# A change to a kernel

A Trainium2 kernel in raw Bass. Each change is traced through the code before it is run; then its result is given, and at the end why.

## The inputs

From the reference program:

~~~python
D_MODEL = 1024
BATCH = 1
SEQ = 512
DEPTH = 2
MLA_HEADS = 8
MLA_Q_LORA = 256
MLA_KV_LORA = 128
MLA_NOPE = 64
MLA_ROPE = 32
MLA_V = 64
MLA_WIDTH = MLA_HEADS * MLA_V
DIFF_HEADS = 4
DIFF_HEAD_DIM = 64
DIFF_WIDTH = DIFF_HEADS * 2 * DIFF_HEAD_DIM
DIFF_ROT = DIFF_HEAD_DIM // 4
ROPE_THETA = 500000.0
Q_BLOCK = 128
DEEPNORM_ALPHA = (2 * DEPTH) ** 0.25
DEEPNORM_BETA = (8 * DEPTH) ** -0.25
LN_EPS = 1e-5
RMS_EPS = 1e-6
IN_SPLITS = (MLA_Q_LORA, MLA_KV_LORA, MLA_ROPE, MLA_WIDTH,
             DIFF_WIDTH, DIFF_WIDTH, DIFF_WIDTH, DIFF_WIDTH, 2 * D_MODEL)
IN_COLS = sum(IN_SPLITS)
SSM_WIDTH = 512
SSM_GROUP = 16
SSM_GROUPS = SSM_WIDTH // SSM_GROUP
SSM_STATE = 64
LOG_DT_MIN = math.log(1e-3)
LOG_DT_MAX = math.log(1e-1)
ATTN_HEADS = 8
HEAD_DIM = 64
ATTN_WIDTH = ATTN_HEADS * HEAD_DIM
D_FF = 2816
FFN_RES = 0.5
N_SUB = 3
IN_WIDTH = SSM_WIDTH + 3 * ATTN_WIDTH + ATTN_HEADS + 2 * D_MODEL
_drawn_inputs = setup_inputs
def setup_inputs(seed=0):
    out = dict(first_inputs(seed))
    for name, value in second_inputs(seed + 1).items():
        if name != "x":
            out[name + "_2"] = value
    return out
def setup_inputs(seed=0):
    import zlib
    import numpy as np
    out = dict(_drawn_inputs(seed))
    spreads = {}
    factors = {'g_q': 8.0,
     'w_q_up': 3.417,
     'g_kv': 8.0,
     'w_kv_up': 3.075,
     'diff_lambda': 2.829,
     'g_diff': 8.0,
     'w_branch_a': 3.06,
     'b_merge': 8.0,
     'mod_b_2': 2.9,
     'norm_pre_2': 4.306,
     'norm_post_2': 5.621,
     'ssm_a_re_2': 200.0,
     'ssm_a_im_2': 65.64,
     'ssm_log_dt_2': 80.832,
     'ssm_b_re_2': 118.52,
     'ssm_b_im_2': 114.736,
     'ssm_c_re_2': 126.632,
     'ssm_c_im_2': 125.856}
    for name, (base, spread) in spreads.items():
        noise = np.random.default_rng([zlib.crc32(name.encode()), seed]).standard_normal(out[name].shape)
        drawn = base * np.exp(spread * noise) if base else spread * noise
        out[name] = __import__('jax').numpy.asarray(drawn.astype(out[name].dtype))
    for name, factor in factors.items():
        out[name] = (out[name] * factor).astype(out[name].dtype)
    return out
~~~

## The kernel

This version passes the check below. Parts that the changes do not touch are left out, as marked.

~~~python
import math
import numpy as np
import concourse.bass as bass
from concourse import mybir
from contextlib import ExitStack
F32 = mybir.dt.float32
F32R = mybir.dt.float32r
ALU = mybir.AluOpType
ACT = mybir.ActivationFunctionType
AX = mybir.AxisListType
P = 128
D = 1024
T = 512
DEPTH = 2
KT = D // P
TT = T // P
HA, QL, KVL, NOPE, ROPE, VH = 8, 256, 128, 64, 32, 64
# ... lines 18 to 26 left out
C_KR = QL + KVL
C_GA = C_KR + ROPE
C_QD = C_GA + AW
C_KD = C_QD + DW
C_VD = C_KD + DW
C_GB = C_VD + DW
C_G = C_GB + DW
RING = 4
BLK = 1024
SW, SG, SN, SP_ = 512, 16, 16, 64
NG = SW // SG
# ... lines 38 to 45 left out
CH = 8
NC = T // CH
# ... lines 48 to 56 left out
def rotary_table(rot, places, offsets):
    half = rot // 2
# ... lines 59 to 68 left out
def constants():
    ca, sa, ra = rotary_table(ROPE, P, [NOPE])
    cd, sd, rd = rotary_table(ROT, P, [0, DH])
    mask = np.where(np.arange(P)[None, :] <= np.arange(P)[:, None], 0.0, -1e30).astype(np.float32)
# ... lines 73 to 79 left out
class Ring:
    def __init__(self, raw, hi, lo):
        self.raw, self.hi, self.lo = raw, hi, lo
    def signals(self, sem):
        own = Ring(self.raw, self.hi, self.lo)
        own.load = [sem(f"w_load{s}") for s in range(RING)]
        own.hi_done, own.lo_done, own.used = sem("w_hi_done"), sem("w_lo_done"), sem("w_used")
# ... lines 87 to 92 left out
        self.x_ready = self.sem("x_split")
# ... lines 94 to 96 left out
def fetch(sp, ring, n, s, src):
# ... lines 98 to 100 left out
    dst = ring.raw[s][:, 0:k * c].rearrange("p (k c) -> p k c", k=k)
# ... lines 102 to 120 left out
def values(nc, pe, ring, b0, xh, xl, out, after=None):
# ... lines 122 to 142 left out
        last = nc.tensor.matmul(out[r, 0:P], weight, x[:, g * P:(g + 1) * P], start=start, stop=stop)
# ... lines 144 to 147 left out
        last = nc.tensor.matmul(out[:, g * P:(g + 1) * P], one_row, r, start=True, stop=True)
# ... lines 149 to 151 left out
        last = nc.tensor.matmul(out[:, t * P:(t + 1) * P], r[:, t:t + 1].broadcast_to([P, P]), ident, start=True, stop=True)
    return last
def first_block(nc, block, mem, consts, own, prev, after, bank, xT, xh, xl, l, w_in, g_q, w_q_up, g_kv, w_kv_up,
                diff_lambda, g_diff, w_branch_a, w_branch_b, b_merge, w_out, ln_gamma, ln_beta,
                lam_dram, c, mod_w, mod_cols, x_dram, tables, big):
    ident, rot_a, rot_d, rope_dram, ones, eps = consts
# ... lines 158 to 179 left out
    SG = mem("SG", [P, 2 * TT, T], F32)
# ... lines 181 to 232 left out
    B_QD, B_KD, B_UP, B_VD, B_GA, B_GB, B_F = 4, 8, 12, 16, 20, 24, 28
# ... lines 234 to 257 left out
    per = {B_VD: 2, B_VD + 1: 2, B_VD + 2: 2, B_VD + 3: 3, B_GA: 3, B_GA + 1: 2, B_GA + 2: 2}
# ... lines 259 to 264 left out
    FIRST_CH, HALF = 16, 8
# ... lines 266 to 270 left out
    before = [max((d for d in range(i) if slot_of[d] is not None and slot_of[d] == slot_of[i]), default=-1) for i in range(NCH)]
    load_at, at = [], 0
    for i in range(NCH):
# ... lines 274 to 276 left out
        first = B_VD + 2 if i < 3 else B_VD + 9 if i < FIRST_CH else B_GB + 8
        at = max(at, first if before[i] < 0 else chunk_at[before[i]] + 9)
# ... lines 279 to 289 left out
    def hold(label, b):
        turn[label] = (b, used[b])
        used[b] += 1
# ... lines 293 to 301 left out
    for label, b in (("sum_lat", 4), ("rkr", 6), ("root_q", 5), ("root_kv", 7)):
# ... lines 303 to 348 left out
    for i, label in enumerate(order):
# ... lines 350 to 356 left out
    for i, label in enumerate(order):
# ... lines 358 to 360 left out
    for label, b in ((("mod", NGR - 5), 4), (("mod", NGR - 4), 5), (("out", 4), 6), (("mod", NGR - 3), 7), (("out", 5), 4),
                     (("mod", NGR - 2), 5), (("out", 6), 6), (("out", 7), 7), (("mod", NGR - 1), 4), ("near", 0), ("mean", 1), ("square", 2),
                     ("rstd", 3), ("moved", 5)):
        hold(label, b)
    own.used, own.end, own.spreads, own.s_spread = used, B_END, 2 + HD, s_spread
# ... lines 366 to 368 left out
    def free(pe, label):
        b, k = turn[label]
        if k:
            pe.wait_ge(evac[b], k)
        elif prev is not None:
            pe.wait_ge(prev.evac[b], prev.used[b])
        return bank[b]
    def held(label):
        return bank[turn[label][0]]
    def read(ins, label):
        return ins.then_inc(evac[turn[label][0]], 1)
    def wait_read(eng, label):
        b, k = turn[label]
        eng.wait_ge(evac[b], k + 1)
# ... lines 383 to 391 left out
    def _(sp):
        def source(n):
            if n < B_UP:
                first = ([0, P, 2 * P, C_KR - NOPE] + [C_QD + m * P for m in range(4)] + [C_KD + m * P for m in range(4)])[n]
# ... lines 396 to 402 left out
            kind, m = filler(n)
            ap, first = {"ga": (w, C_GA), "gb": (w, C_GB), "g1": (w, C_G), "g2": (w, C_G + D),
                         "ba": (wba, 0), "bb": (wbb, 0), "out": (wo, 0)}[kind]
            return ap[:, :, first + m * P:first + (m + 1) * P]
        def modulation(i):
            slot, first = slot_of[i], i // 4 * 512
# ... lines 409 to 423 left out
        def half(h):
# ... lines 425 to 431 left out
        if prev is None:
            sp.dma_start(tables[:, :], big[:, :]).then_inc(s_tab, 16)
            for i in range(4):
                part = slice(i * 256, i * 256 + 256)
# ... lines 436 to 475 left out
    def _(pe):
# ... lines 477 to 519 left out
        def swap(i, src, rot, rows=slice(0, P)):
# ... lines 521 to 579 left out
        def fill(n):
            kind, m = filler(n)
# ... lines 582 to 731 left out
    def _(act):
# ... lines 733 to 735 left out
        def copy(dst, label, src, scale=1.0):
# ... lines 737 to 758 left out
        for q, dst, b0, scale in (("qd", QD, B_QD, DH ** -0.5), ("kd", KD, B_KD, 1.0)):
# ... lines 760 to 817 left out
        def root_of(h):
            act.wait_ge(s_sums, 3 + h)
            nc.scalar.activation(head_r[:, 4 * h:4 * h + 4], held(("sumd", h))[:, 0:4], ACT.Sqrt, bias=eps[:, 1:2]).then_inc(s_std, 1)
        def gate(n):
            kind, m = filler(n)
            act.wait_ge(ring.used, n + 1)
            if kind == "gb":
                nc.scalar.activation(SG[:, 4 + m, :], held((kind, m))[:, :], ACT.Tanh, scale=0.5).then_inc(s_th, 1)
# ... lines 826 to 870 left out
        nc.scalar.activation(lstd[:, :], lvar[:, :], ACT.Sqrt, bias=eps[:, 2:3]).then_inc(s_std, 1)
        for m in range(KT):
            act.wait_ge(s_norm, m + 1)
            nc.scalar.activation(xT[:, m, :], xT[:, m, :], ACT.Identity, bias=vcol[:, V_LB + m:V_LB + m + 1]).then_inc(s_final, 1)
            if after is not None:
                act.wait_ge(s_final, m + 1)
                nc.scalar.activation(xh[:, m, :], xT[:, m, :], ACT.Copy).then_inc(s_high, 1)
# ... lines 878 to 880 left out
    def _(dve):
# ... lines 882 to 927 left out
        for i, label in enumerate(("root_q", "root_q", "root_kv")):
# ... lines 929 to 1035 left out
        def taken(n):
            kind, m = filler(n)
# ... lines 1038 to 1060 left out
        for t in range(4):
            wait_read(dve, ("o", t))
            split_dve(nc, dve, step, YAh[:, t, :], YAl[:, t, :], SG[:, t, :]).then_inc(s_ya, 1)
# ... lines 1064 to 1160 left out
        def low_next(m):
            if after is not None:
                dve.wait_ge(s_high, m + 1)
                V.tensor_tensor(xl[:, m, :], xT[:, m, :], xh[:, m, :].bitcast(F32), ALU.subtract).then_inc(after.x_ready, 1)
# ... lines 1165 to 1181 left out
SECOND_SIGNALS = (
    "vectors_in", "vectors_turned", "modulation", "h_split", "square", "square_taken", "y_scaled", "y_square",
    "y_cross", "mean_ready", "root_ready", "root_spread", "tanh", "hidden", "m_in", "gate_out0",
    "gate_out1", "gate_in0", "gate_in1", "y_sum", "dve_step", "tables", "pre_std", "post_ready", "scaled", "new_mean",
    "h_high", "y_added", "out_turned", "out_written")
# ... lines 1187 to 1193 stand in the diff
    def __init__(self, nc, ctx, ring, tag, layer, mixer):
        Signals.__init__(self, nc, ctx, ring, tag)
        self.s = {x: self.sem(x) for x in SECOND_SIGNALS}
        self.s.update(mixer)
        self.since = {x: n * layer for x, n in MIXER_SIGNALS.items()}
        self.bank_used = None
# ... lines 1200 to 1206 stand in the diff
    GP = NG // 2
    V_MB, V_NP, V_NQ, V_FB, NV = 0, 72, 96, 120, 121
    vrow = mem("vrow2", [P, P], F32)
# ... lines 1210 to 1213 left out
    prow = mem("prow", [P, P], F32)
    pcol = mem("pcol", [P, 3, GP], F32)
    ldt = mem("ldt", [P, 2], F32)
# ... lines 1217 to 1238 left out
    mem.at = big
# ... lines 1240 to 1242 left out
    Cr, Ci = mem("Cr", [P, GP, 9, SG], F32), mem("Ci", [P, GP, 9, SG], F32)
    Kn = mem("Kn", [P, CH, P], F32)
    Btr, Bti = mem("Btr", [P, GP, P], F32), mem("Bti", [P, GP, P], F32)
    Mt = mem("Mt", [P, NG, P], F32)
# ... lines 1247 to 1252 left out
        return dict(over="vcol2", skip=64 * i) if i < 8 else dict(over="ones", skip=64 * i)
    small = {x: mem(x, [P, GP], mybir.dt.int32 if x == "ki" else F32, **home(x)) for x in places}
    small.update((x, mem(x, [P, GP], F32)) for x in ("rho", "u_r", "u_i", "v_r", "v_i"))
# ... lines 1256 to 1258 left out
    mem.at = big
    fwide = mem("fwide", [P, KT, P], F32, over="VT")
    fwh, fwl = mem("fwh", [P, KT, P], F32R, over="Kn"), mem("fwl", [P, KT, P], F32R, over="VT", skip=4 * KT * P)
    half = 4 * GP * NC
    T1r, T1i = mem("T1r", [P, GP, P], F32, over="Mt"), mem("T1i", [P, GP, P], F32, over="Mt", skip=4 * GP * P)
    ct = [mem(f"ct{i}", [P, GP, CH, SG], F32, over=x) for i, x in enumerate(("Btr", "Bti"))]
    ccol = mem("ccol", [P, 2, GP, SG], F32, over="Mt")
    crow = mem("crow", [P, 2, 4, 2, SP_], F32, over="Mt", skip=4096)
    z1, z2 = (mem(x, [P, GP, NC // 2], F32, over="Mt", skip=8192 + i * half // 2) for i, x in enumerate(("z1", "z2")))
    tt_ = [mem(f"tt{i}", [P, GP, P], F32, over="Btr", skip=i * 4 * GP * P) for i in range(2)]
    U = mem("U", [P, NG, NC], F32, over="us")
# ... lines 1270 to 1276 stand in the diff
    gtv = gt[:, :, :].rearrange("p t (c s) -> p t s c", s=CH)
    stg = [mem(f"stg{i}", [P, T], F32, over=x) for i, x in enumerate(("Br", "rstd"))]
    gr = [mem(f"gr{i}", [P, T], F32, over="us", skip=4 * T * i) for i in range(4)]
    PTr = [mem(f"PT2{i}", [P, TT, P], F32, over="Btr", skip=half + i * 16 * P) for i in range(2)]
    oh, ol = mem("oh", [P, 4, T], F32R, over="Cr"), mem("ol", [P, 4, T], F32R, over="Ci")
    MH, ML = mem("MH2", [P, KT, T], F32R, over="QT2"), mem("ML2", [P, KT, T], F32R, over="Mt")
# ... lines 1283 to 1287 left out
    def hold(label, b):
        turn[label] = (b, used[b])
        used[b] += 1
# ... lines 1291 to 1301 left out
    for label, b in (("sq0", 7), ("ysq0", 6), ("ycr0", 5), ("post0", 4), ("pre1", 7)):
# ... lines 1303 to 1325 left out
        hold(("g", f), f % 4 if f < NFA - 2 else f - NFA + 8)
    NI = HF * TT
    NS = NI // 2
# ... lines 1329 to 1341 stand in the diff
    for m in range(KT):
        for i, x in enumerate(("zv", "zg", "ab")):
            hold((x, m), 3 * (m % 2) + i)
    for m in range(KT):
        hold(("mo", m), m % 4)
    for label, b in (("sq1", 7), ("ysq1", 6), ("ycr1", 5), ("post1", 4), ("pre2", 7)):
# ... lines 1348 to 1357 left out
        for label, b in (("sq2", 7), ("ysq2", 6), ("ycr2", 5), ("post2", 4), ("pre3", 7)):
            hold(label, b)
    own.bank_used = used
# ... lines 1361 to 1368 left out
    def free(pe, label):
        b, k = turn[label]
        if k:
            pe.wait_ge(evac[b], k)
        elif prev is not None:
            pe.wait_ge(prev.evac[b], prev.bank_used[b])
        return bank[b]
    def held(label):
        return bank[turn[label][0]]
    def read(ins, label):
        return ins.then_inc(evac[turn[label][0]], 1)
    def wait_read(eng, label):
        b, k = turn[label]
        eng.wait_ge(evac[b], k + 1)
# ... lines 1383 to 1401 left out
    fin = [ffn_w_in[bass.ds(l, 1), i].rearrange("a (k p) c -> p (a k) c", p=P) for i in range(2)]
    fout = [ffn_w_out[bass.ds(l, 1), i].rearrange("a (k p) c -> p (a k) c", p=P) for i in range(2)]
    def rows(ap, layer):
        if len(ap.shape) == 3:
            return ap[bass.ds(layer, 1)].rearrange("a i (k c) -> (a i k) c", c=P)
        return ap[bass.ds(layer, 1)].rearrange("a (k c) -> (a k) c", c=P)
    @block.sync
    def _(sp):
        def parameters():
            sp.dma_start(prow[0:GP, :], a_re[bass.ds(l, 1)].rearrange("a (g h) p -> (a g) (h p)", h=2)).then_inc(s["params_in"], 16)
            sp.dma_start(prow[GP:2 * GP, :], a_im[bass.ds(l, 1)].rearrange("a (g h) p -> (a g) (h p)", h=2)).then_inc(s["params_in"], 16)
            sp.dma_start(ldt[2 * GP:3 * GP, :], log_dt[bass.ds(l, 1)].rearrange("a (g h) -> (a g) h", h=2)).then_inc(s["params_in"], 16)
            for dst, ap in ((Br, b_re), (Bi, b_im)):
                sp.dma_start(dst[:, :, :], ap[bass.ds(l, 1)].rearrange("a (g h) p n -> (h p) (a g) n", h=2)).then_inc(s["params_in"], 16)
            with nc.allow_non_contiguous_dma(reason="eight columns and eight numbers"):
                sp.dma_start(fw[:, :, :], mix[:, :, M_F:M_F + HF]).then_inc(s["params_in"], 16)
            for a in range(4):
                own = ssm_d[bass.ds(l, 1)].rearrange("a (q j h m) -> a q j h m", q=2, j=CH, h=2)[:, a % 2, :, a // 2, :]
                sp.dma_start(dmat[32 * a:32 * a + SG, :, :], own.broadcast_to([SG, CH, SG])).then_inc(s["params_in"], 16)
        def ffn(sub):
            def hidden(i):
                for b in range(4):
                    col = i * (2 * P) + (b // 2 * P + b % 2 * FF)
                    cols = bass.ds(col, P) if not isinstance(i, int) else slice(col, col + P)
# ... lines 1426 to 1459 left out
        for i, ap in enumerate((c_re, c_im)):
            for d in range(2):
                sp.dma_start(crow[:, i, :, d, :], ap[bass.ds(l, 1)].rearrange("a (t g) m p -> (g m) (a t) p", t=4)).then_inc(s["c_rows"], 16)
# ... lines 1463 to 1466 left out
        sp.dma_start(u_dram.rearrange("(t p) c -> p t c", p=P), us[:, :, :, :].rearrange("p t s c -> p t (s c)")).then_inc(s["u_out"], 16)
        for b in range(4):
            fetch(sp, ring, B_V + b, b, mix[:, 2 * b:2 * b + 2, M_V:M_V + SW])
        sp.wait_ge(s["u_out"], since["u_out"] + 16)
        uv = u_dram.rearrange("(g n) (s c) -> n s g c", n=SG, s=CH)
        for t in range(CH):
            sp.dma_start(U[t * SG:(t + 1) * SG, :, :], uv[:, t, :, :]).then_inc(s["u_in"], 16)
        def taps(*steps):
            for t in steps:
                for a in range(4):
                    to = Mt[t * SG:(t + 1) * SG, :, 0:(CH - t) * SG].rearrange("p (q j h) c -> p q j h c", q=2, h=2)[:, a % 2, :, a // 2, :]
                    sp.dma_start(to, Kn[32 * a:32 * a + SG, :, t * SG:P]).then_inc(s["m_in"], 16)
        for f in range(10):
            gate(f)
        sp.wait_ge(s["m_cleared"], since["m_cleared"] + 1)
        sp.wait_ge(s["skip_added"], since["skip_added"] + 4)
        for i in range(4):
            taps(2 * i, 2 * i + 1)
            gate(10 + i)
        for f in (14, 15):
# ... lines 1487 to 1498 stand in the diff
            sp.wait_ge(*kept(f))
        for m in range(2, KT):
# ... lines 1501 to 1507 left out
            for v in range(2):
                sp.dma_start(gr[m % 2 * 2 + v][:, :], g_dram[2 * (KT - 1 - m) + v]).then_inc(s[f"gate_in{m % 2}"], 16)
# ... lines 1510 to 1522 left out
    def _(pool):
# ... lines 1524 to 1535 left out
        nc.gpsimd.memset(Mt[:, :, :].rearrange("p g c -> p (g c)"), 0.0).then_inc(s["m_cleared"], 1)
# ... lines 1537 to 1540 left out
    def _(pe):
# ... lines 1542 to 1544 left out
        def product(out, n, b, kt, x, x_lo, wait=None, off=0, k0=0, total=None, at=0):
            wh, wl = weights(n, b)
            total = total or kt
            for k in range(kt):
                if wait is not None:
                    pe.wait_ge(wait, at + k0 + k + 1)
# ... lines 1551 to 1554 left out
        def products(labels, n0, x, x_lo, at, banks=None):
            banks = banks or [free(pe, label) for label in labels]
            order = [(k, b) for k in range(KT - 2) for b in range(4)] + [(k, b) for b in range(4) for k in (KT - 2, KT - 1)]
            for k, b in order:
                if b == 0:
                    pe.wait_ge(s["h_split"], at + k + 1)
# ... lines 1561 to 1599 left out
        def turn_vectors(label, to):
            pe.wait_ge(to["vectors_in"], 64)
            nc.tensor.transpose(free(pe, label)[:, 0:NV], vrow[0:NV, :], ident[0:NV, 0:NV]).then_inc(to["vectors_turned"], 1)
        if prev is None:
            turn_vectors("vec", s)
        def ffn(sub):
# ... lines 1606 to 1620 left out
            for m in range(KT):
                pe.wait_ge(evac[m % 2], m // 2 + turn[f"out{sub}"][m % 2])
                for b in range(4):
                    n = 4 * m + (B_OF[sub] + b)
                    if sub == m == 0 and b == 2:
                        pe.wait_ge(s["dt_spread"], since["dt_spread"] + 1)
                        out = free(pe, "prow")
                        nc.tensor.transpose(out[:, 0:3 * GP], prow[0:3 * GP, :], ident[0:3 * GP, 0:3 * GP]).then_inc(s["vectors_turned"], 1)
# ... lines 1629 to 1636 left out
        pe.wait_ge(s["c_rows"], since["c_rows"] + 64)
        for i, label in enumerate(("crow_r", "crow_i")):
# ... lines 1639 to 1645 left out
        pe.wait_ge(s["f_split"], since["f_split"] + 1)
# ... lines 1647 to 1665 left out
        for i in range(2):
            out = free(pe, ("kt", i))
            for j in range(4 * i, 4 * i + 4):
                o = out[:, j % 4 * P:(j % 4 + 1) * P]
                for a in (0, 2, 1, 3):
                    gp, h = a % 2 * 8 + j, a // 2
                    r, to = slice(h * SP_, h * SP_ + SP_), slice(32 * a, 32 * a + 32)
# ... lines 1673 to 1677 left out
        for i in range(8):
            src = (T1r, T1i)[i // 4]
# ... lines 1680 to 1689 left out
        for part, label in ((Btr, "xr"), (Bti, "xi")):
            for i in range(2):
                out = free(pe, (label, i))
                for g8 in range(8):
                    gp = 8 * i + g8
                    for h in range(2):
                        r = slice(h * SP_, (h + 1) * SP_)
                        last = nc.tensor.matmul(out[r, g8 * NC:(g8 + 1) * NC], part[:, gp, r], U[:, 2 * gp + h, :], start=True, stop=True)
                last.then_inc(s["injected"], 1)
        for f in range(3, NFA - 1):
            gate(f)
        pe.wait_ge(s["cum_ready"], since["cum_ready"] + 1)
        for t in range(4):
            wait_read(pe, ("q", t))
# ... lines 1704 to 1716 left out
                nc.tensor.matmul(out[side][:, q * P:n], ident_r[:, :], mask_r[:, :], start=False, stop=True).then_inc(s["scores"], 1)
        def y_product(i):
            if i == 0:
# ... lines 1720 to 1733 stand in the diff
            out = free(pe, ("t", j))
            for k in range(q + 1):
                last = nc.tensor.transpose(out[:, k * P:(k + 1) * P], PX[j % 4][:, k * P:(k + 1) * P], ident[:, :])
# ... lines 1737 to 1749 left out
                        ins.then_inc(s["attended"], 1)
        scores(0)
        scores(1)
# ... lines 1753 to 1765 stand in the diff
            n = B_MG + 2 * m
            if m == 0:
                pe.wait_ge(s["z_split"], since["z_split"] + 4)
# ... lines 1769 to 1773 left out
        for m in range(KT):
            product(free(pe, ("mo", m)), B_MO + m, m % 4, KT, MH, ML, wait=s["merged"] if m == 0 else None, at=since["merged"]).then_inc(ring.used, 1)
        exit_norm(1)
        ffn(1)
        if after is None:
            for k in range(KT):
                pe.wait_ge(s["y_sum"], 8 * 2 + k + 1)
                to = free(pe, ("out", k))
# ... lines 1782 to 1785 left out
    def _(act):
# ... lines 1787 to 1798 left out
        def sqrt_table():
            nc.scalar.activation(warm[:, :], eps[:, 0:1], ACT.Sqrt).then_inc(s["tables"], 1)
        def take_y(i, m, src):
# ... lines 1802 to 1806 left out
            nc.scalar.activation(y[:, m, :], src, ACT.Identity, scale=post_s[:, i, m:m + 1]).then_inc(s["y_scaled"], 1)
            if i < EXITS:
                nc.scalar.activation((tot["ysq"] if into else ysq[m % 2])[:, :], src, ACT.Square, scale=post_s[:, i, m:m + 1]).then_inc(s["y_square"], 1)
# ... lines 1810 to 1812 left out
        def exit_norm(i):
            act.wait_ge(s["mean_ready"], i + 2 - E0)
            root(post_r, f"sq{i}")
            if i < EXITS:
                act.wait_ge(s["new_mean"], i + 1)
                nc.scalar.activation(pre_r, ms[:, :], ACT.Sqrt, bias=eps[:, 0:1]).then_inc(s["pre_std"], 1)
        def shift(i, k):
            to, at = stage(i)
            if k < KT - 1:
                act.wait_ge(to["scaled"], 7 * at + k + 1)
            else:
                wait_read(act, f"pre{i}")
            nc.scalar.activation(xh[:, k, :], th[k % 2][:, :], ACT.Identity, bias=modc[:, at, 0, k:k + 1]).then_inc(to["h_high"], 1)
# ... lines 1826 to 1828 left out
        def fetch_vectors(layer, to):
            for a, ap in ((V_MB, rows(mod_b, layer)), (V_NP, rows(norm_pre, layer)), (V_NQ, rows(norm_post, layer))):
                act.dma_start(vrow[a:a + ap.shape[0], :], ap).then_inc(to["vectors_in"], 16)
            act.dma_start(vrow[V_FB:V_FB + 1, :].rearrange("a (x h) -> a x h", h=HF),
                          forget_b[bass.ds(layer, 1)][:, None, :].broadcast_to([1, P // HF, HF])).then_inc(to["vectors_in"], 16)
        if prev is None:
            fetch_vectors(l, s)
        def ffn(sub):
# ... lines 1837 to 1855 left out
            for m in range(KT):
# ... lines 1857 to 1861 left out
                if sub == 0 and m == 0:
                    act.wait_ge(s["r_ready"], since["r_ready"] + 1)
                    nc.scalar.activation(small["tx"][:, :], small["r"][:, :], ACT.Tanh, scale=0.5).then_inc(s["tanh_r"], 1)
                if sub == 0 and m == 2:
                    act.wait_ge(s["x_ready"], since["x_ready"] + 1)
                    nc.scalar.activation(small["tx"][:, :], small["x"][:, :], ACT.Tanh, scale=0.5).then_inc(s["tanh_x"], 1)
                    act.wait_ge(s["angle_ready"], since["angle_ready"] + 1)
                    nc.scalar.activation(small["s1"][:, :], small["yr"][:, :], ACT.Sin).then_inc(s["sines"], 1)
                    nc.scalar.activation(small["sh"][:, :], small["yr"][:, :], ACT.Sin, scale=0.5).then_inc(s["sines"], 1)
# ... lines 1871 to 1886 left out
        for t in range(4):
            act.wait_ge(ring.used, B_U + t + 1)
            read(nc.scalar.activation(us[:, t, :, :], held(("u", t)).rearrange("p (c s) -> p s c", s=CH), ACT.Copy), ("u", t))
            hi(B_U + 4 + t)
        for q, dst, b0, scale in (("k", KTr, B_K, 1.0), ("q", QT, B_Q, 64 ** -0.5)):
            for t in range(4):
                act.wait_ge(ring.used, b0 + t + 1)
                read(nc.scalar.activation(dst[:, t, :], held((q, t)), ACT.Copy, scale=scale), (q, t))
                hi(b0 + 4 + t)
        act.wait_ge(s["f_logits"], since["f_logits"] + 1)
        act.wait_ge(s["params_in"], since["params_in"] + 16 * 10)
        nc.scalar.activation(fl[1][:, :], held("f")[:, :], ACT.Identity, bias=fb[:, :]).then_inc(s["f_biased"], 1)
        read(nc.scalar.activation(fl[0][:, :], held("f")[:, :], ACT.Abs, bias=fb[:, :]), "f")
        wait_read(act, "f")
        nc.scalar.activation(fl[0][:, :], fl[0][:, :], ACT.Exp, scale=-1.0).then_inc(s["f_exp"], 1)
        act.wait_ge(s["f_exp"], since["f_exp"] + 1)
        nc.scalar.activation(fl[0][:, :], fl[0][:, :], ACT.Ln, bias=ones[:, 3, 0:1]).then_inc(s["f_log"], 1)
# ... lines 1904 to 1910 left out
        def gate(f):
# ... lines 1912 to 1917 left out
            dst = buffer(f) if f < 12 else gr[(f // 2 + 1) % 2 * 2 + f % 2]
            read(nc.scalar.activation(dst[:, :], held(("g", f)), ACT.Tanh, scale=0.5), ("g", f))
            hi(B_G + 4 + f)
            if f < 12:
                wait_read(act, ("g", f))
                act.dma_start(g_dram[f], dst[:, :]).then_inc(kept(f)[0], 16)
# ... lines 1924 to 1929 left out
        for i in range(8):
            act.wait_ge(s["b_turned"], since["b_turned"] + i + 1)
            dst = (Btr, Bti)[i // 4]
            read(nc.scalar.activation(dst[:, i % 4 * 4:i % 4 * 4 + 4, :].rearrange("p g c -> p (g c)"), held(("bt", i)), ACT.Copy), ("bt", i))
        for f in range(2, NFA - 1):
# ... lines 1935 to 1945 stand in the diff
                nc.scalar.activation(gt[:, t - 1, :], gt[:, t - 1, :], ACT.Tanh, scale=math.sqrt(2 / math.pi)).then_inc(s["gelu_tanh"], 1)
        def exps(j):
            n = (place(j)[1] + 1) * P
# ... lines 1949 to 1953 left out
        def keep_pair(p):
            act.wait_ge(s["attended"], since["attended"] + 2 * p + 2)
            nc.scalar.activation(oh[:, p, :], held(("o", p)), ACT.Copy).then_inc(s["o_high"], 1)
# ... lines 1957 to 1960 left out
        for j in range(NI):
# ... lines 1962 to 1965 left out
            read(nc.scalar.activation(PTr[side][:, 0:q + 1, :],
                                      held(("t", j))[:, 0:(q + 1) * P].rearrange("p (k t) -> p k t", t=P), ACT.Copy), ("t", j))
            if side:
                g = j // 2
                for i in (2 * g + 4, 2 * g + 5):
                    if i < NI:
# ... lines 1972 to 1977 stand in the diff
            gelu(j)
        keep_pair(HF // 2 - 1)
# ... lines 1980 to 2005 left out
    def _(dve):
# ... lines 2007 to 2023 left out
        def take_vectors(layer, label, to, post):
            dve.wait_ge(to["vectors_turned"], 1)
# ... lines 2026 to 2029 left out
            V.tensor_tensor(flat[:, None, :], mod_cols[:, bass.ds(layer, 1), :], vcol[:, None, 0:MODC // P], ADD).then_inc(to["modulation"], 1)
            dve.wait_ge(to["modulation"], 1)
# ... lines 2032 to 2034 left out
            V.tensor_scalar(post[:, 2, :], post[:, 2, :], 0.5, None, MUL).then_inc(to["post_ready"], 1)
        if prev is None:
            take_vectors(l, "vec", s, post_s)
        def cross(i, m):
            dve.wait_ge(s["y_scaled"], 8 * i + m + 1)
            to = tot["ycr"] if m == 0 else ycr[m % 2]
            V.tensor_tensor(to[:, :], y[:, m, :], xT[:, m, :], MUL).then_inc(s["y_cross"], 1)
# ... lines 2042 to 2051 left out
        def entry_norm():
# ... lines 2053 to 2056 left out
            at = {}
# ... lines 2058 to 2068 left out
        def low(i, k):
            to, at = stage(i)
            dve.wait_ge(to["h_high"], 8 * at + k + 1)
            V.scalar_tensor_tensor(xl[:, k, :], th[k % 2][:, :], modc[:, at, 0, k:k + 1], xh[:, k, :].bitcast(F32), ADD, SUB).then_inc(to["h_split"], 1)
        def exit_norm(i):
# ... lines 2074 to 2089 left out
            at = {}
            def part(k):
# ... lines 2092 to 2097 left out
            def added(k):
                if k == KT - 1:
                    wait_read(dve, label)
                else:
                    dve.wait_ge(step.sem, at[k])
                V.tensor_tensor(xT[:, k, :], xT[:, k, :], y[:, k, :], ADD).then_inc(s["y_sum"], 1)
            def scaled(k):
                to, to_i = stage(i + 1)
                dve.wait_ge(s["y_sum"], 8 * i + k + 1)
                if k >= 2:
                    dve.wait_ge(to["h_split"], 8 * to_i + k - 1)
                ins = V.scalar_tensor_tensor(th[k % 2][:, :], xT[:, k, :], pre_s[:, to_i, k:k + 1], held(nxt), MUL, MUL)
                ins.then_inc(to["scaled"] if k < KT - 1 else evac[turn[nxt][0]], 1)
# ... lines 2111 to 2127 left out
            to, to_i = stage(i + 1)
            dve.wait_ge(to["h_split"], 8 * to_i + KT)
# ... lines 2130 to 2135 left out
        def prepare(m):
            if m == 0:
                dve.wait_ge(s["vectors_turned"], 2)
                read(V.tensor_copy(pcol[:, :, :].rearrange("p i g -> p (i g)"), held("prow")[:, 0:3 * GP]), "prow")
                wait_read(dve, "prow")
# ... lines 2141 to 2144 left out
                V.scalar_tensor_tensor(f["r"], f["kf"], -LN2_LO, f["r"], MUL, ADD).then_inc(s["r_ready"], 1)
# ... lines 2146 to 2149 left out
            if m == 1:
                dve.wait_ge(s["tanh_r"], since["tanh_r"] + 1)
# ... lines 2152 to 2157 left out
                V.tensor_tensor(f["x"], f["re"], f["dt"], MUL).then_inc(s["x_ready"], 1)
                dve.wait_ge(s["x_ready"], since["x_ready"] + 1)
# ... lines 2160 to 2165 left out
                V.tensor_scalar(f["yr"], f["yr"], PI_IN, -PI_IN, ALU.min, ALU.max).then_inc(s["angle_ready"], 1)
            if m == 3:
                dve.wait_ge(s["tanh_x"], since["tanh_x"] + 1)
# ... lines 2169 to 2172 left out
                dve.wait_ge(s["sines"], since["sines"] + 2)
# ... lines 2174 to 2201 left out
        def ffn(sub):
            part = 2 * sub
# ... lines 2204 to 2207 left out
            def hidden(i):
                step.n = i * 2 + base
                for v in range(2):
# ... lines 2211 to 2217 left out
                    to = bass.ds(i * 2 + v, 1)
                    ts(HH[:, to, :], t[:, None, :], 0.5, MUL)
                    V.scalar_tensor_tensor(HL[:, to, :], t[:, None, :], 0.5, HH[:, to, :].bitcast(F32), MUL, SUB).then_inc(s["hidden"], 1)
            with nc.vector.Fori(0, FT // 2) as i:
                hidden(i)
            step.n = base + FT
            if sub == 0:
                dve.wait_ge(s["params_in"], since["params_in"] + 16 * 10)
                V.tensor_copy(prow[2 * GP:3 * GP, :].rearrange("g (h p) -> g h p", h=2),
                              ldt[2 * GP:3 * GP, :, None].broadcast_to([GP, 2, SP_])).then_inc(s["dt_spread"], 1)
                for a in range(4):
                    q = slice(32 * a, 32 * a + SG)
                    step.mark(V.tensor_tensor(dmat[q, :, :], dmat[q, :, :], ident[q, None, q].broadcast_to([SG, CH, SG]), MUL))
                for a in range(4):
                    ts(pick[32 * a:32 * a + 32, :], ident[32 * a:32 * a + 32, 32 * a:32 * a + HF], -1.0, MUL)
                step.done(dve, V.tensor_copy(ident_r[:, :], ident))
# ... lines 2234 to 2249 left out
        split_dve(nc, dve, step, fwh[:, :, :], fwl[:, :, :], fwide[:, :, :]).then_inc(s["f_split"], 1)
# ... lines 2251 to 2259 left out
        while k < NC:
# ... lines 2261 to 2263 left out
            if k < NC:
                cmul(f[c2], f[d2], f[a], f[b], f[a], f[b], f["w1"], f["w2"])
                a, b, c2, d2 = c2, d2, a, b
        for i, label in enumerate(("crow_r", "crow_i")):
            dve.wait_ge(s["c_turned"], since["c_turned"] + i + 1)
            for h in range(2):
                r = slice(h * SP_, (h + 1) * SP_)
                src = held(label)[r, :].rearrange("p (q h m) -> p q h m", h=2, m=SG)[:, :, h, :]
                ins = V.tensor_copy(ccol[r, i, :, :], src)
                if h:
                    read(ins, label)
                    wait_read(dve, label)
                else:
                    step.done(dve, ins)
        full = [P, GP, CH, SG]
# ... lines 2279 to 2285 left out
        V.tensor_tensor(Cr[:, :, 0:CH, :], ta, tb, SUB).then_inc(s["c_powers"], 1)
# ... lines 2287 to 2314 left out
        V.tensor_copy(mask_r[:, :], mask).then_inc(s["cum_ready"], 1)
        for i in range(2):
            wait_read(dve, ("kt", i))
        for a in range(4):
            own = Kn[32 * a:32 * a + SG, :, P - SG:P]
            V.tensor_tensor(own, own, dmat[32 * a:32 * a + SG, :, :], ADD).then_inc(s["skip_added"], 1)
# ... lines 2321 to 2341 left out
        for i in range(2):
# ... lines 2343 to 2347 left out
            V.tensor_tensor(Xr[:, g, :], t1, t2, SUB).then_inc(s["states"], 1)
# ... lines 2349 to 2353 left out
        def gelu(j):
            t, what = divmod(j - 21, 2)
            if what == 0 and 0 <= t < 4:
                dve.wait_ge(s["gelu_square"], since["gelu_square"] + t + 1)
                ts(gt[:, t, :], gt[:, t, :], 0.044715, MUL, 1.0, ADD)
                V.tensor_tensor(gtv[:, t, :, :], gtv[:, t, :, :], ych[:, t, :, :], MUL).then_inc(s["gelu_arg"], 1)
            t -= 1
            if what == 0 and 0 <= t < 4:
                dve.wait_ge(s["gelu_tanh"], since["gelu_tanh"] + t + 1)
                stt(gtv[:, t, :, :], gtv[:, t, :, :], 1.0, ych[:, t, :, :], ADD, MUL)
                ts(zh[:, t, :], gt[:, t, :], 0.5, MUL)
                V.scalar_tensor_tensor(zl[:, t, :], gt[:, t, :], 0.5, zh[:, t, :].bitcast(F32), MUL, SUB).then_inc(s["z_split"], 1)
# ... lines 2366 to 2416 left out
class Memory:
    def __init__(self, nc, base, end):
        self.nc, self.at, self.end, self.place, self.tag = nc, base, end, {}, ""
    def __call__(self, name, shape, dtype, over=None, skip=0):
# ... lines 2421 to 2424 left out
        if over is None:
            at = self.at
            self.at += size
            assert self.at <= self.end, (name, self.at - self.end)
        else:
            at = self.place[over] + skip
        self.place[name] = at
        return self.nc.alloc_sbuf_tensor_at(name + self.tag, shape, dtype, offset=at)
def program(nc, out, arg):
    big_np, rope_np, lam_np = constants()
    rope_dram = nc.inline_tensor(rope_np, name="rotary")
# ... lines 2436 to 2438 left out
    with ctx:
        base = (nc.sbuf_base + 31) // 32 * 32
        size = (nc.sbuf_usable_end - base) // 32 * 32 - 64
        ctx.enter_context(nc.sbuf_tensor("arena", [P, size // 4], F32))
        mem = Memory(nc, base, base + size)
        bank = [ctx.enter_context(nc.psum_tensor(f"bank{b}", [P, T], F32))[:, :] for b in range(8)]
        tables = mem("tables_sb", [P, big_np.shape[1]], F32)
        ident, rot_a, rot_d, mask = (tables[:, i * P:(i + 1) * P] for i in range(4))
        ones = mem("ones", [P, 4, P], F32)
        eps = mem("eps", [P, 4], F32)
        ring = Ring(*([mem(f"w_{kind}{s}", [P, BLK], dtype) for s in range(RING)]
                      for kind, dtype in (("raw", F32), ("hi", F32R), ("lo", F32R))))
        mod_cols = mem("mod_cols", [P, DEPTH, MODC // P], F32)
# ... lines 2452 to 2458 stand in the diff
        own = [Signals(nc, first_ctx, ring, f"_l{l}") for l in range(DEPTH)]
        block = work.enter_context(nc.Block())
        for l in range(DEPTH):
            mem.at, mem.tag = start, f"_l{l}"
            first_block(nc, block, mem, (ident, rot_a, rot_d, rope_dram, ones, eps), own[l], own[l - 1] if l else None,
# ... lines 2464 to 2466 left out
        mem.tag = ""
        numbers = [x.num for signals in own for x in signals.sems]
# ... lines 2469 to 2472 left out
        mem.at = start
        carried = (mem("fb", [P, 1], F32), mem("modc", [P, NSUB, 3, KT], F32), mem("pre_s", [P, NSUB, KT], F32),
                   mem("ms", [P, P], F32, over="tables_sb", skip=4 * P), [mem(f"post_s{i}", [P, NSUB, KT], F32) for i in range(DEPTH)])
        behind = mem.at
        second_ctx, work = ExitStack(), ExitStack()
        mixer = {x: second_ctx.enter_context(nc.semaphore(x)) for x in MIXER_SIGNALS}
        own = [SecondSignals(nc, second_ctx, ring, f"_s{l}", l, mixer) for l in range(DEPTH)]
# ... lines 2480 to 2486 stand in the diff
FIRST = ["w_in", "g_q", "w_q_up", "g_kv", "w_kv_up", "diff_lambda", "g_diff", "w_branch_a", "w_branch_b",
         "b_merge", "w_out", "ln_gamma", "ln_beta"]
SECOND = [x + "_2" for x in ("mod_b", "norm_pre", "norm_post", "ffn_w_in", "ffn_w_out", "mix_w_in",
                             "forget_b", "ssm_a_re", "ssm_a_im", "ssm_log_dt", "ssm_b_re", "ssm_b_im", "ssm_c_re",
                             "ssm_c_im", "ssm_d", "glu_w", "attn_w_out", "mix_w_out")]
# ... lines 2492 to 2506 left out
~~~

## The check

Each version is built for the chip and then run in the instruction-level simulator with its race detector on. The run must end, and the outputs must be finite and agree with the reference within bounds. A version can fail by a data race, a semaphore race, a deadlock, NaN or inf, wrong values, a read of memory that it has not written, or a refusal by the build. The simulator fills memory that was never written with NaN and refuses most reads of bytes that still belong to an earlier tile. The race detector takes semaphore waits and drains, with what follows from them, as order. Queue order serves between TensorE's matmuls and transposes, except in the row-tile case below; on another engine it does not order a compute instruction's write after an earlier compute instruction's read, whatever the distance. It also counts as data races, when nothing orders them, two engines on one PSUM bank and 32-partition quadrant, reads included; two matmuls from different row tiles of one tiling mode into one bank and quadrant; and two Pool instructions in which different Q7 cores both read or both write the same 16 partitions, the cores being counted from each operand's start partition. A wait on an engine's compute instruction covers its earlier compute instructions. Most reads of SBUF or PSUM bytes last written under another tensor's name are refused, padding included.

## Change 1, to the kernel above

~~~diff
--- before.py
+++ after.py
@@ -1187,7 +1187,7 @@
 MIXER_SIGNALS = dict(
     params_in=160, dt_spread=1, tanh_r=1, tanh_x=1, sines=2, r_ready=1, x_ready=1, angle_ready=1, c_rows=64,
     c_turned=2, b_powers=2, b_turned=8, c_powers=2, k_taps=2, m_cleared=1, u_out=16, u_in=128, injected=4, states=4,
-    chunk_out=4, y_out=128, y_in=16, gelu_square=4, gelu_arg=4, gelu_tanh=4, skip_added=4, z_split=4, f_split=1,
+    chunk_out=4, y_turned=4, gelu_square=4, gelu_arg=4, gelu_tanh=4, skip_added=4, z_split=4, f_split=1,
     f_logits=1, f_biased=1, f_exp=1, f_log=1, cum_ready=1, scores=HF * TT, maxima=HF * TT, probs=HF * TT,
     turned=HF * TT, attended=HF, o_high=HF // 2, merged=KT)
 class SecondSignals(Signals):
@@ -1200,7 +1200,7 @@
 def second_block(nc, block, mem, consts, own, prev, after, carried, out, bank, xT, xh, xl, l, mod_b, norm_pre,
                  norm_post, ffn_w_in, ffn_w_out, mix_w_in, forget_b, a_re, a_im, log_dt, b_re, b_im,
                  c_re, c_im, ssm_d, glu_w, attn_w_out, mix_w_out, mod_cols):
-    ident, mask, ones, eps, u_dram, y_dram, g_dram = consts
+    ident, mask, ones, eps, u_dram, g_dram = consts
     ring, evac, s, since = own.ring, own.evac, own.s, own.since
     EXITS = 2 if after is None else NSUB
     E0 = 0 if prev is None else 1
@@ -1270,7 +1270,7 @@
     Er, Ei = (mem(x, [P, GP, NC], F32, over="th0", skip=i * half) for i, x in enumerate(("Er", "Ei")))
     sa, sb = (mem(x, [P, GP // 2, NC], F32, over="Btr", skip=half + i * half // 2) for i, x in enumerate(("sa", "sb")))
     Zr, Zi, Xr = (mem(x, [P, GP, NC], F32, over="Btr", skip=i * half) for i, x in ((0, "Zr"), (2, "Zi"), (3, "Xr")))
-    Yc = mem("Yc", [P, NG, NC], F32, over="Kn")
+    Yt = mem("Yt", [P, CH, NG // 2, SG], F32, over="Kn")
     gt = mem("gt", [P, 4, T], F32, over="Kn")
     ych = mem("ych", [P, 4, CH, NC], F32, over="Bti")
     zh, zl = mem("zh", [P, 4, T], F32R, over="Bti"), mem("zl", [P, 4, T], F32R, over="Kn")
@@ -1329,13 +1329,15 @@
     YS = 2
     for f in range(NFA, NF):
         hold(("g", f), 7)
-    for j in range(2 * YS + 8):
+    for j in range(2 * YS + 16):
         hold(("t", j), 4)
     for i in range(4):
         hold(("y", i), 5)
+    for i in range(4):
+        hold(("yt", i), 5)
     for j in range(NI):
         hold(("s", j), j % 4)
-        if j >= 2 * YS + 8:
+        if j >= 2 * YS + 16:
             hold(("t", j), 4 + j % 2)
     for p in range(HF // 2):
         hold(("o", p), 6)
@@ -1487,12 +1489,6 @@
             gate(f)
         for i in range(3):
             merge_block(i)
-        wait_read(sp, ("y", 3))
-        yv = y_dram.rearrange("(g m) (t c) -> m t g c", m=SG, t=CH)
-        for t in range(CH):
-            sp.dma_start(yv[:, CH - 1 - t, :, :], Yc[t * SG:(t + 1) * SG, :, :]).then_inc(s["y_out"], 16)
-        sp.wait_ge(s["y_out"], since["y_out"] + 16 * 8)
-        sp.dma_start(ych[:, :, :, :].rearrange("p t s c -> p t (s c)"), y_dram.rearrange("(t p) c -> p t c", p=P)).then_inc(s["y_in"], 16)
         for i in range(3, 10):
             merge_block(i)
         for f in (10, 11):
@@ -1720,14 +1716,27 @@
                 pe.wait_ge(s["m_in"], 16 * 32)
                 pe.wait_ge(s["states"], since["states"] + 4)
             out = free(pe, ("y", i))
-            for g8 in range(8):
-                g = 16 * (i // 2) + 2 * g8 + i % 2
-                r = slice(g % 2 * SP_, g % 2 * SP_ + SP_)
-                o = out[:, g8 * NC:(g8 + 1) * NC]
-                nc.tensor.matmul(o, Mt[:, g, :], U[:, g, :], start=True, stop=False)
-                nc.tensor.matmul(o, Cr[r, g // 2, 0:8, :].rearrange("p j m -> p (j m)"), Xr[r, g // 2, :], start=False, stop=False)
-                last = nc.tensor.matmul(o, Ci[r, g // 2, 0:8, :].rearrange("p j m -> p (j m)"), Zi[r, g // 2, :], start=False, stop=True)
+            for g4 in range(4):
+                o = [out[half * NC:(half + 1) * NC, g4 * P:(g4 + 1) * P] for half in range(2)]
+                at = [16 * half + 4 * i + g4 for half in range(2)]
+                for half, g in enumerate(at):
+                    nc.tensor.matmul(o[half], U[:, g, :], Mt[:, g, :], start=True, stop=False)
+                for x, to in ((Xr, Cr), (Zi, Ci)):
+                    for half, g in enumerate(at):
+                        r = slice(g % 2 * SP_, g % 2 * SP_ + SP_)
+                        last = nc.tensor.matmul(o[half], x[r, g // 2, :], to[r, g // 2, 0:8, :].rearrange("p j m -> p (j m)"),
+                                                start=False, stop=x is Zi)
             last.then_inc(s["chunk_out"], 1)
+        def turn_y(i):
+            out = free(pe, ("yt", i))
+            half, first = i // 2, i % 2 * 8
+            r = slice(half * NC, (half + 1) * NC)
+            wait_read(pe, ("y", 3))
+            for j in range(CH):
+                t = CH - 1 - j
+                last = nc.tensor.transpose(out[:, t * NC:(t + 1) * NC],
+                                           Yt[r, j, first:first + 8, :].rearrange("p g m -> p (g m)"), ident[r, r])
+            last.then_inc(s["y_turned"], 1)
         def turn_probs(j):
             q = place(j)[1]
             pe.wait_ge(s["probs"], since["probs"] + j + 1)
@@ -1753,13 +1762,15 @@
         gate(NFA - 1)
         for g in range(NS):
             turn_probs(2 * g)
-            if g < YS + 4:
+            if g < YS + 8:
                 scores(g + 2)
             turn_probs(2 * g + 1)
-            if YS + 4 <= g < NS - 2:
+            if YS + 8 <= g < NS - 2:
                 scores(g + 2)
             if YS <= g < YS + 4:
                 y_product(g - YS)
+            if YS + 4 <= g < YS + 8:
+                turn_y(g - YS - 4)
             gate_parts(g)
             attend(g)
         for m in range(KT):
@@ -1935,11 +1946,15 @@
             gate(f)
         def take_chunk(i):
             act.wait_ge(s["chunk_out"], since["chunk_out"] + i + 1)
-            read(nc.scalar.activation(Yc[:, 16 * (i // 2):16 * (i // 2) + 16, :].rearrange("p (g h) c -> p h g c", h=2)[:, i % 2], held(("y", i)).rearrange("p (g c) -> p g c", g=8), ACT.Copy), ("y", i))
+            read(nc.scalar.activation(Yt[:, :, 4 * i:4 * i + 4, :].rearrange("p j g m -> p g j m"),
+                                      held(("y", i)).rearrange("p (g j m) -> p g j m", g=4, j=CH), ACT.Copy), ("y", i))
+        def keep_y(i):
+            act.wait_ge(s["y_turned"], since["y_turned"] + i + 1)
+            read(nc.scalar.activation(ych[:, i, :, :], held(("yt", i)).rearrange("p (s c) -> p s c", s=CH), ACT.Copy), ("yt", i))
         def gelu(j):
             t, what = divmod(j - 20, 2)
             if what == 0 and 0 <= t < 4:
-                act.wait_ge(s["y_in"], since["y_in"] + 16)
+                wait_read(act, ("yt", 3))
                 nc.scalar.activation(gtv[:, t, :, :], ych[:, t, :, :], ACT.Square).then_inc(s["gelu_square"], 1)
             if what == 0 and 0 <= t - 1 < 4:
                 act.wait_ge(s["gelu_arg"], since["gelu_arg"] + t)
@@ -1972,6 +1987,8 @@
                         exps(i)
                 if YS <= g < YS + 4:
                     take_chunk(g - YS)
+                if YS + 4 <= g < YS + 8:
+                    keep_y(g - YS - 4)
                 f, ks = parts[g]
                 if KT - 1 in ks:
                     gate(f)
@@ -2452,7 +2469,7 @@
         xT = mem("xT", [P, KT, T], F32)
         xh = mem("xh", [P, KT, T], F32R)
         xl = mem("xl", [P, KT, T], F32R)
-        u_dram, y_dram = (nc.dram_tensor(x, (SW, T), F32, kind="Internal").ap() for x in ("u_scratch", "y_scratch"))
+        u_dram = nc.dram_tensor("u_scratch", (SW, T), F32, kind="Internal").ap()
         g_dram = nc.dram_tensor("g_scratch", (12, P, T), F32, kind="Internal").ap()
         start = mem.at
         first_ctx, work = ExitStack(), ExitStack()
@@ -2480,7 +2497,7 @@
         block = work.enter_context(nc.Block())
         for l in range(DEPTH):
             mem.at, mem.tag = behind, f"_s{l}"
-            second_block(nc, block, mem, (ident, mask, ones, eps, u_dram, y_dram, g_dram), own[l], own[l - 1] if l else None,
+            second_block(nc, block, mem, (ident, mask, ones, eps, u_dram, g_dram), own[l], own[l - 1] if l else None,
                          own[l + 1] if l + 1 < DEPTH else None, carried, out, bank, xT, xh, xl, l, *(arg[x] for x in SECOND), mod_cols)
         work.close()
         second_ctx.close()
~~~

### Trace

1. Hunks in order.
- `MIXER_SIGNALS` drops `y_out` and `y_in` and gains `y_turned=4`.
- `y_dram` leaves `consts`, the allocation and the call.
- `Yc` becomes `Yt [P, CH, NG//2, SG]`, still over `Kn`.
- The bank plan: bank 4 alone serves `t` for j < 20 (was 12), and four `yt` follow four `y` on bank 5.
- SP loses the wait on `("y", 3)`, eight stores, their wait and the reload.
- `y_product` swaps its operands and writes two 64-partition halves. `turn_y` is new.
- The PE loop moves the `scores` threshold from 6 to 10 and runs `turn_y` at g = 6..9.
- ACT gets a new `take_chunk` view and `keep_y`. `gelu` waits on `("yt", 3)`.

2. Sizes. `Yt` is 8·16·16·4 = 8192 bytes, and `Yc` was 32·64·4 = 8192. `Kn` holds 4096, so both spill over the first 4096 bytes of `Btr`, where `Zr` lies. `PTr` starts at `Btr`+4096, so it stays clear. `ych` covers `Bti`, that is `Zi` (`Btr`+8192) and `Xr` (`Btr`+12288).

3. Do the bytes still have live readers when `take_chunk(0)` writes? The old chunk 0 touched only the first 4096 bytes. The new one writes `Yt[:, :, 0:4, :]`, spread over all 8192, `Zr` included. Before any y product, PE waits `m_in` at 512 (the taps that read `Kn`) and `states` at +4, which covers the earlier DVE work on `Zr`. ACT then waits `chunk_out`. Ordered.

4. Values of `y_product`. Old: stationary `Mt[:, g, :]`, moving `U[:, g, :]`, giving [(j m), c]. New: stationary `U` [128, 64], moving `Mt` [128, 128], giving [c, (j m)], which is its transpose. The state terms swap likewise: `Xr` [64, 64] against `Cr` [64, 128], then `Zi` against `Ci`. For i=0, g4=0 the groups are 0 and 16; for i=1, g4=2 they are 6 and 22; for i=3, g4=3 they are 15 and 31. All 32 occur once. The outputs fill 4·128 = 512 columns and start at partition 0 or 64, both legal column positions.

5. Accumulation bits. `start=True` for half 0 clears quadrants 0-1 of bank 5, and for half 1 quadrants 2-3. The Trainium skill's PSUM page makes the zero region bank × written quadrants. The next g4 starts only after both previous groups got `stop`. No partial sum is lost.

6. Do different row tiles meet in one bank? The old loop kept one parity per evacuation: `g = 16*(i//2)+2*g8+i%2`. The new parity is g4 % 2. Into quadrant 0 of bank 5 go: full K=128; `Xr` rows 0-63; `Zi` rows 0-63; full K=128; `Xr` rows 64-127; `Zi` rows 64-127. The state products have K=64, M=64, so tiles at rows 0 and 64 of one mode do both write this bank and quadrant with no semaphore between them.

7. Does anything separate them? The g4=1 product `U[:, g, :], Mt[:, g, :]` is issued between, for each half. It uses all 128 rows, which is another tiling mode, and writes the same bank and quadrants. The stated exception concerns different row tiles of one mode. From rows 0-63 to the full product it does not apply, nor from the full product to rows 64-127. Queue order thus holds on each link, and together they order the outer pair. The Trainium skill's TensorE page also has matmuls start and end in program order, though its PSUM page warns of row-tile collisions. A detector that compared the outer pair alone would object. The interleaving of halves keeps one parity at a time, so there is never an adjacent crossing. This is the main remaining risk.

8. Copy-out. ACT views the bank as g=4, j=8, m=16 and the destination as g stride 16, j stride 256, m stride 1: a partition dim and three free dims, fp32, PSUM to SBUF. It fits the four-dim operand form. Chunks i=0..3 fill g slots 0..15 in every j on all 128 partitions, so `Yt` is fully written under its own name.

9. Turning. i=0: half 0, slots 0-7. i=1: half 0, slots 8-15. i=2: half 1, slots 0-7. i=3: half 1, slots 8-15. The groups are thus 8i..8i+7, channels 128i..128i+127, matching the old `"(t p) c -> p t c"`. Input [64, 128], `ident[r, r]` [64, 64] on the same rows, output [128, 64] at column block CH-1-j. The old store put tap t at CH-1-t, so the reversal agrees. Eight blocks fill 512 columns.

10. Row tiles in turning: i=1 uses rows 0-63 and i=2 rows 64-127, both on bank 5. Does a wait lie between? `free(pe, ("yt", 2))` waits for the evacuation of `yt1`, which waited `y_turned`. That pair is closed by semaphores.

11. Read after write of `Yt`: `wait_read(pe, ("y", 3))` covers all four ACT copies. Does `keep_y(0)` overwrite `Zi` too early? It waits `y_turned` +1, a PE increment after every y product.

12. `gt` shares bytes with `Yt`. The first Square, at j=20, follows `wait_read(act, ("yt", 3))`, and `keep_y(3)` waited for the last transposes. The same wait covers ACT's own read of `ych`. DVE reads `ych` after `gelu_square`, so it inherits the order.

13. Progress. Bank 5 order is y0..y3 at g=2..5, yt0..yt3 at g=6..9, then t21 at g=10; the holds have that order. At g=9, j=18 and 19 use bank 4. At g=10, t20 takes bank 4 and t21 bank 5. ACT does the copies of g, then exps 2g+4 and 2g+5, then `take_chunk` or `keep_y`. `scores(g+2)` is already issued by PE at that g, before `turn_probs(2g+1)` for g < 10. At g=10 to 13 it comes after, using two t banks, and ACT needs those scores only after its copies. `turn_y(0)` at g=6 needs `take_chunk(3)`, which is at g=5 on ACT. `keep_y(3)` at g=9 precedes `gelu(20)`. No cycle.

14. Removed SP waits. Later SP loads into `gr` share `us` with `U`. The lines guarding those loads are partly left out, but they come after ten merge blocks and the kept gates. ACT's own gates from f=12 write `gr` under the unchanged `parts` schedule, and `y_product` stays at g=2..5. The `merge_block` body is left out; its weight loads need no y data.

15. Counts: `y_turned` rises four per layer against `since` = 4·layer. The evacuation waits use generated counts. No printed use of `y_in`, `y_out` or `y_dram` remains.

16. Weighing: values, aliases and progress close. The riskiest new access is the row-64 `Xr` product after the row-0 `Zi` product in bank 5, closed by the full-array `Mt` product between them. If that separation is not accepted, the failure would be a data race. The forecast is a pass, with that reservation.

Verdict before the run: it passes the check (chance of passing: 66 in 100).

### Result

The version failed with a data race.

~~~text
PsumBankConflict: PSUM bank conflict (core 0): PE WRITE(bank5) and the earlier PE WRITE(bank5) both use PSUM bank 5, partitions 0-31, and nothing orders them: the earlier instruction is PE instruction #6661 and engine PE is only synchronized with PE instructions through #6647. PSUM collision: two Tensor Engine matmuls from different row tiles (stationary operands at SBUF partitions 0 and 64, tiling mode 64x64) write the same PSUM bank quadrant (partitions 0-63 and 0-63) without ordering. The PE array runs different row tiles of one tiling mode concurrently; on trn2 this is NRT error 1004 (PSUM_COLLISION) at 4 or more fp32 columns per matmul and silently wrong sums at 1-2 columns.
Prior Instruction I-13248 :  PE Matmult out=[dt.float32@bank5_set:[[512, 64], [1, 128]]] in=[dt.float32@Ci_s0_10764_set:[[2304, 64], [1, 128]], dt.float32@Zi_s0_10824_set:[[1024, 64], [1, 64]]] start_tensor_calc=False stop_tensor_calc=True tile_size=(64, 64) tile_position=(0, 0) 
Current Instruction I-13252 :  PE Matmult out=[dt.float32@bank5_set+128:[[512, 64], [1, 128]]] in=[dt.float32@Cr_s0_10763_set+147456:[[2304, 64], [1, 128]], dt.float32@Xr_s0_10825_set+65536:[[1024, 64], [1, 64]]] start_tensor_calc=False stop_tensor_calc=False tile_size=(64, 64) tile_position=(64, 0) 
~~~

## Trying a fix

Step 6 found this pair. I-13248 is the `Zi` product of g=0 at tile (0, 0); I-13252 is the `Xr` product of g=1 at (64, 0), from `4 * i + g4`. A repair needs one parity per `y` evacuation, in `take_chunk` too.

~~~diff
--- before.py
+++ after.py
@@ -1719,5 +1719,5 @@
             for g4 in range(4):
                 o = [out[half * NC:(half + 1) * NC, g4 * P:(g4 + 1) * P] for half in range(2)]
-                at = [16 * half + 4 * i + g4 for half in range(2)]
+                at = [16 * half + 8 * (i // 2) + 2 * g4 + i % 2 for half in range(2)]
                 for half, g in enumerate(at):
                     nc.tensor.matmul(o[half], U[:, g, :], Mt[:, g, :], start=True, stop=False)
@@ -1947,5 +1947,5 @@
         def take_chunk(i):
             act.wait_ge(s["chunk_out"], since["chunk_out"] + i + 1)
-            read(nc.scalar.activation(Yt[:, :, 4 * i:4 * i + 4, :].rearrange("p j g m -> p g j m"),
+            read(nc.scalar.activation(Yt[:, :, 8 * (i // 2):8 * (i // 2) + 8, :].rearrange("p j (g h) m -> p h g j m", h=2)[:, i % 2],
                                       held(("y", i)).rearrange("p (g j m) -> p g j m", g=4, j=CH), ACT.Copy), ("y", i))
         def keep_y(i):
~~~

Each `y` label now uses state rows 0-63 or 64-127 only, and `free(pe, ("y", i))` waits for ACT's copy before the parity changes. The four copies still fill all 16 slots of `Yt`, now with g stride 32, in three free dims, so `turn_y` needs no change. Counts and space stay the same. The remaining risk is a fault further on, in the turning, the aliases or left-out lines, that the first one hid. Chance of passing: 85 in 100.

The patched version passed the check.

The run confirms that one row tile per `y` label closes the race, and that the regrouped slots in `take_chunk` still give the right values; the patched version was not run on a chip. The patch cures the fault: the crossing now falls at the existing `free(pe, ("y", i))`. It adds no wait and keeps the turning on PE. "Needs one parity per `y` evacuation" is too strong: one row tile per output half, or a bank per parity, would also meet the rule.

## Why change 1 failed

The deciding rule stands in the stated check: queue order does not serve across row tiles of one mode that write one bank and quadrant. The old loop kept one parity per `i`, and `free(pe, ("y", i))` waited for the evacuation before the parity changed.

For a chip, the PSUM page reports error 1004 for different row tiles in one bank and quadrant. Whether the full-row product between separates them there is not run, and the TensorE page says matmuls complete in program order, so harm is unclear.

The trace in hindsight. Step 7 went wrong. It argued "Queue order thus holds on each link, and together they order the outer pair." That chained queue order through the full `Mt` product as if it were synchronization. The outer pair needs order of its own, and from one g4 to the next there is neither a wait nor an evacuation.

The contrast with the old loop, already noted in step 6, showed what had kept parities apart. Step 7's "never an adjacent crossing" tested adjacency, which the rule does not ask for. It even named the detector's objection and set it aside. Step 16 then called the risk "closed by the full-array `Mt` product". Step 10 had asked the right question of the turning: whether a wait lies between the row tiles.

Steps 8 and 9 hold: the patched version changes the order in which the slots of `Yt` are filled, and leaves the turning as it was.

To carry over. When a change swaps matmul operands or regroups their outputs, list for each PSUM bank and quadrant the row tiles whose writes no semaphore wait or drain orders. Two row tiles of one mode in such a list fail this check even with a full-row matmul between them.
